# A change to a kernel

A Trainium2 kernel in raw Bass. Each change is traced through the code before it is run; then its result is given, and at the end why.

## The inputs

From the reference program:

~~~python
D_MODEL = 1024
BATCH = 1
SEQ = 512
DEPTH = 1
DEC_BATCH = 8
DEC_SEQ = 8
PAST_LEN = 4096
PAGE_SIZE = 128
N_BRANCH = 4
BR_WIDTH = D_MODEL // 2
SGU_GROUPS = 4
SGU_CHUNK = 128
SGU_GDIM = BR_WIDTH // SGU_GROUPS
LRU_HEADS = 4
LRU_HDIM = BR_WIDTH // LRU_HEADS
CONV_W = 4
LRU_C = 8.0
POOL_WINDOWS = (2, 4, 8, 16)
POOL_GROUPS = len(POOL_WINDOWS)
POOL_GDIM = BR_WIDTH // POOL_GROUPS
POOL_BUF = max(POOL_WINDOWS) - 1
HG_HEADS = 4
HG_DK = BR_WIDTH // HG_HEADS
HG_DV = BR_WIDTH // HG_HEADS
HG_CHUNK = 64
N_MEM = 256
X_HEADS = 4
X_HDIM = D_MODEL // X_HEADS
N_EXPERTS = 16
N_GROUPS = 4
EXPERTS_PER_GROUP = N_EXPERTS // N_GROUPS
TOP_K = 2
D_EXPERT = D_MODEL // 2
DN_ALPHA = (2 * DEPTH) ** 0.25
DN_BETA = (8 * DEPTH) ** -0.25
LN_EPS = 1e-5
RMS_EPS = 1e-6
SPLIT_POINTS = tuple(BR_WIDTH * k for k in range(1, 10))
IN_WIDTH = 9 * BR_WIDTH + N_BRANCH * D_MODEL
kernel_name = 'hybrid_gated_sgu_rglru_pool_hgrn2_moe_step'
~~~

The reference program's inputs, by name, type and shape:

~~~text
x_prompt: float32 [1, 512, 1024]
x_sample: float32 [8, 8, 1024]
mem_prompt: float32 [1, 256, 1024]
cache_mem_k: float32 [1, 8, 256, 4, 256]
cache_mem_v: float32 [1, 8, 256, 4, 256]
state_conv: float32 [1, 8, 3, 512]
state_rglru: float32 [1, 8, 512]
state_pool: float32 [1, 8, 15, 512]
state_hgrn: float32 [1, 8, 4, 128, 128]
ln_in_g: float32 [1024]
ln_in_b: float32 [1024]
w_in: float32 [1, 1024, 8704]
b_in: float32 [1, 8704]
sgu_ln_g: float32 [1, 512]
sgu_ln_b: float32 [1, 512]
sgu_w: float32 [1, 4, 128, 128]
sgu_b: float32 [1, 4, 128]
conv_w: float32 [1, 4, 512]
conv_b: float32 [1, 512]
lru_wr: float32 [1, 4, 128, 128]
lru_br: float32 [1, 512]
lru_wi: float32 [1, 4, 128, 128]
lru_bi: float32 [1, 512]
lru_lambda: float32 [1, 512]
pool_w: float32 [1, 4, 128, 128]
pool_b: float32 [1, 512]
pool_scale: float32 [1, 512]
hgrn_lb: float32 [1, 512]
hgrn_norm_g: float32 [1, 128]
w_branch: float32 [1, 4, 512, 1024]
w_out: float32 [1, 1024, 1024]
x_wq: float32 [1, 1024, 1024]
x_wk: float32 [1, 1024, 1024]
x_wv: float32 [1, 1024, 1024]
x_wo: float32 [1, 1024, 1024]
ln_g: float32 [1, 3, 1024]
ln_b: float32 [1, 3, 1024]
router_w: float32 [1024, 16]
router_b: float32 [16]
e_wg: float32 [1, 16, 1024, 512]
e_wu: float32 [1, 16, 1024, 512]
e_wd: float32 [1, 16, 512, 1024]
~~~

## The kernel

This version passes the check below. Parts that the changes do not touch are left out, as marked.

~~~python
from contextlib import ExitStack
import numpy as np
import concourse.bass as bass
from concourse import mybir
F32 = mybir.dt.float32
F32R = mybir.dt.float32r
I32 = mybir.dt.int32
ALU = mybir.AluOpType
ACT = mybir.ActivationFunctionType
AX = mybir.AxisListType.X
D = 1024
W = 512
TP = 512
NSEQ, LSEQ = 8, 8
TS = NSEQ * LSEQ
T = TP + TS
P = 128
KD = D // P
KW = W // P
TILES = [P] * (TP // P) + [TS]
NT = len(TILES)
HALF = T // 2
# ... lines 23 to 25 left out
NE, NG, EPG, DE = 16, 4, 4, 512
ALPHA = 2.0 ** 0.25
LN_EPS, RMS_EPS = 1e-5, 1e-6
# ... lines 29 to 31 left out
LEVELS = (64, 32, 16, 8, 4, 2, 1)
SLOT = 2048
ITEMS = TP // P + NSEQ
PEEL = 4
MOE_T = 24
SPARE = MOE_T - NE
RAW, HIS, LEAD = 10, 5, 4
GU, GV, GY, GX, GC, GQ, GF, GI, GO, GZ = range(10)
PAR_BIN = 0
# ... lines 41 to 45 left out
C_ID, C_ONE, C_TRI, C_STRI, C_MASK = 0, 128, 256, 384, 512
# ... lines 47 to 50 left out
C_N = C_RC + 4 * 16
# ... lines 52 to 76 left out
def psum_schedule():
    uses, count = {}, [0] * 8
    def add(name, bank):
        uses[name] = (bank, count[bank])
        count[bank] += 1
# ... lines 82 to 135 left out
        low(f"att{t}b")
        add(f"zT{t}a", 4 + 2 * t % 3)
        add(f"zT{t}b", 4 + (2 * t + 1) % 3)
# ... lines 139 to 144 stand in the diff
    return uses, merge_base
def query_units():
    return [(c, 2 * m + half) for half in range(2) for c in range(4) for m in range(2)]
def expert_steps():
    steps, pieces = [("x", 0)], []
# ... lines 150 to 171 left out
def mixer_steps():
# ... lines 173 to 177 left out
    for h in range(1, KW):
        at = 15 * h - 13
# ... lines 180 to 182 left out
    weight = {"prep": 5, "keys": 2, "out": 2, "norm": 3}
# ... lines 184 to 299 left out
    slots = [2, RING, RING + 1, RING + 2, 0, 1, 3, RING + 3, 4, 5, 2, 3]
# ... lines 301 to 308 left out
Z_RAW, Z_HI = 4, 3
RING = 6
STEP = 256
def trunk(nc, x_p, x_s, mem, ck, cv, st_conv, st_h, st_pool, st_hg, ln_in_g, ln_in_b, w_in, b_in, sgu_g, sgu_b_ln,
# ... lines 313 to 315 left out
    uses, merge_base = psum_schedule()
    moe_steps, pieces = expert_steps()
# ... lines 318 to 327 left out
    x2_d = nc.dram_tensor("x2_scratch", (T, D), F32, kind="Internal").ap()
    ys_d = nc.dram_tensor("expert_rows", (MOE_T * P, D), F32, kind="Internal").ap()
    with ExitStack() as ctx:
        base = 16512
        def place(name, at, shape, dtype=F32):
            size = int(np.prod(shape[1:]))
            assert base + 4 * (at + size) <= 229344, name
            return nc.alloc_sbuf_tensor_at(name, shape, dtype, offset=base + 4 * at, align_bytes=4)
        def sem(name):
            return ctx.enter_context(nc.semaphore(name))
# ... lines 338 to 360 left out
        lnb = place("lnb", 36864, [P, D])
        s_old = place("s_old", 35840, [P, NSEQ, P])
        s_new = place("s_new", 36864, [P, NSEQ, P])
        cst = place("cst", 37888, [P, C_N])
# ... lines 365 to 402 left out
        small = place("small", 53164, [P, 44])
# ... lines 404 to 426 left out
        xg = place("xg", 10240, [P, 2, D])
        xgT_hi = place("xgT_hi", 12288, [P, KD, P], F32R)
        xgT_lo = place("xgT_lo", 13312, [P, KD, P], F32R)
        y_out = place("y_out", 14336, [P, 2, D])
        hs = place("hs", 16384, [P, DE])
        hT_hi = place("hT_hi", 52160, [P, 4, P], F32R)
# ... lines 433 to 441 stand in the diff
        cols = place("cols", 42424, [P, 12, 20])
        ints = place("ints", 42664, [P, 5, 8], I32)
        eid = place("eid", 42704, [P, SPARE], I32)
        eidf = place("eidf", 42728, [P, SPARE])
# ... lines 446 to 452 stand in the diff
        places = place("places", 30704, [P, P])
        tile_starts = place("tile_starts", 30832, [P, MOE_T])
        tile_numbers = place("tile_numbers", 30856, [P, MOE_T])
        slots = place("slots", 30880, [P, 2 * NT])
        slot_tiles = place("slot_tiles", 30896, [P, 2 * NT])
        tokens = place("tokens", 30912, [P, 2 * NT])
        bank = [ctx.enter_context(nc.psum_tensor(f"bank{b}", [P, 512], F32)) for b in range(8)]
        full = [sem(f"bank{b}_full") for b in range(8)]
        free = [sem(f"bank{b}_free") for b in range(8)]
# ... lines 462 to 464 left out
        def acquire(eng, name):
            b, n = uses[name]
            if n:
                eng.wait_ge(free[b], n)
            return bank[b], full[b]
        def loop_wait(eng, semaphore, value):
            eng.wait_ge(semaphore, value)
            eng.sem_inc(passed, 1)
# ... lines 473 to 501 left out
        def arrived(eng, name):
            b, n = uses[name]
            eng.wait_ge(full[b], n + 1)
            return bank[b], free[b]
# ... lines 506 to 512 left out
        ln_var, ln_std, ln_out = sem("norm_variance"), sem("norm_deviation"), sem("norm_written")
# ... lines 514 to 548 left out
        x2_stored, rt_landed, rt_logit, rt_chosen, rt_slots, rt_eid = (
            sem("x2_stored"), sem("router_inputs_landed"), sem("router_scores"), sem("experts_chosen"),
            sem("slots_written"), sem("tile_experts"))
        hot_ready, xg_landed = sem("slot_table_one_hots"), [sem("rows0_gathered"), sem("rows1_gathered")]
        ys_stored, ya_landed = [sem("expert_rows0_stored"), sem("expert_rows1_stored")], [sem(f"later_rows{t}_gathered") for t in range(NT)]
        w_landed = [sem(f"expert_weights{k}_landed") for k in range(RAW)]
        count_ready = sem("count_constants_ready")
        w_hi_done, w_lo_done, w_first = sem("expert_weights_hi"), sem("expert_weights_lo"), sem("first_halves_used")
        x_hi_out, h_hi_out = sem("expert_rows_hi"), sem("hidden_rows_hi")
        spare_landed, spare_rows, spare_stored = sem("spare_weights_landed"), sem("spare_rows_gathered"), sem("spare_rows_stored")
        def piece_used(eng, n):
            kind, e, part = pieces[n]
            if kind == "d" or part:
                b, use = uses[{"g": f"eG{e}", "u": f"eU{e}", "d": f"eY{chr(39) * part}{e}"}[kind]]
                eng.wait_ge(full[b], use + 1)
# ... lines 564 to 574 stand in the diff
        rows_filled = sem("unused_tiles_filled")
        PAR_LOADS, RAW_LOADS, SMALL_LOADS = 9, 4 + NSEQ, 3
        block = ctx.enter_context(nc.Block())
        @block.sync
        def _(sp):
            def load_x(t):
                src = x_p[0, P * t:P * t + P, :] if t < NT - 1 else x_s.rearrange("b t d -> (b t) d")
                sp.dma_start(x_tok[0:TILES[t], t, :], src).then_inc(x_in[t], 16)
            def slot_free(n):
                if chunks[n][3]:
                    b, use = uses[chunks[n][3]]
                    sp.wait_ge(full[b], use + 1)
            def load(n, parts):
                slot_free(n)
                for dst, src in parts:
                    sp.dma_start(dst, src).then_inc(landed[chunks[n][1]], 16)
# ... lines 591 to 594 left out
            for n, name in enumerate(z_chunks):
                if 1 <= n <= 3:
                    load_x(n)
                if n >= Z_RAW:
                    b, use = uses[z_last[z_chunks[n - Z_RAW]]]
# ... lines 600 to 611 left out
            def merge_load(wait, i, d):
                if isinstance(i, int) and 8 * i + d < 2:
                    b, use = uses[f"v{NT - 1}_{d}"]
# ... lines 615 to 635 left out
            def store_rows(e):
                for name in (f"eY{e}", f"eY'{e}"):
                    b, use = uses[name]
                    sp.wait_ge(free[b], use + 1)
                sp.dma_start(ys_d[P * e:P * e + P, :], y_out[:, e % 2, :]).then_inc(ys_stored[e % 2], 16)
            for n, (kind, e, part) in enumerate(pieces):
                if n >= RAW:
                    piece_used(sp, n - RAW)
                elif n < 4:
                    b, use = uses[f"O{ITEMS - 1}"]
                    sp.wait_ge(full[b], use + 1)
                else:
                    b, use = uses[f"att{NT - 1}b"]
                    sp.wait_ge(full[b], use + 1)
                sp.dma_start(w_raw[n % RAW][:], piece_source(kind, e, part)).then_inc(w_landed[n % RAW], 16)
# ... lines 651 to 664 stand in the diff
                    with sp.If(used > i):
                        b, use = uses[f"eY'{NE + i - 1}"]
                        sp.wait_ge(full[b], use + 1)
                        e = sp.value_load(eid[0:1, i:i + 1], min_val=0, max_val=NE - 1)
                        for k in range(6):
                            if k >= 4:
                                src = e_wd[0, bass.ds(e, 1), :, 512 * (k % 2):512 * (k % 2) + 512].rearrange("a (k p) n -> p (a k) n", p=P)
                            else:
                                w = (e_wg, e_wu)[k // 2][0, bass.ds(e, 1)].rearrange("a (p k) n -> p (a k) n", p=P)
                                src = w[:, 4 * (k % 2):4 * (k % 2) + 4, :]
                            sp.dma_start(w_raw[k][:], src).then_inc(spare_landed, 16)
# ... lines 676 to 682 stand in the diff
                dst = y_p[0, P * t:P * t + P, :] if t < NT - 1 else y_s.rearrange("b t d -> (b t) d")
                sp.dma_start(dst, x_tok[0:TILES[t], t, :]).then_inc(y_stored, 16)
            sp.wait_ge(y_stored, 16 * NT)
        @block.scalar
        def _(act):
            seen = [0]
            def link(ins):
                seen[0] += 1
                ins.then_inc(act_step, 1)
                act.wait_ge(act_step, seen[0])
            def copy_out(name, dst, cols, rows=P):
                ps, fr = arrived(act, name)
                act.activation(dst, ps[0:rows, cols[0]:cols[1]] if len(dst.shape) == 2 else
                               ps[0:rows, cols[0]:cols[1]].rearrange("p (a b) -> p a b", a=dst.shape[1]),
                               ACT.Copy).then_inc(fr, 1)
            act.dma_start(lng[:], ln_in_g.unsqueeze(0).broadcast_to([P, D])).then_inc(ld_first, 16)
            act.dma_start(lnb[:], ln_in_b.unsqueeze(0).broadcast_to([P, D])).then_inc(ld_first, 16)
            act.dma_start(cst[:, C_ID:C_ID + P], cst_in[:, C_ID:C_ID + P]).then_inc(ld_cst, 16)
# ... lines 701 to 705 left out
            def z_out(step):
# ... lines 707 to 714 left out
                col = {"u": GU, "yg": GY, "xb": GX, "c": GC, "q": GQ, "f": GF, "go": GO}[g] * KW + j
                b = pc[:, col:col + 1]
                fn = {"yg": ACT.Gelu_apprx_tanh, "q": ACT.Silu, "go": ACT.Silu}.get(g, ACT.Identity)
                at = half * HALF
                if g == "xb":
                    if half == 0:
                        act.activation(xpad[:, j, 3:3 + HALF], ps[:, 0:HALF], fn, bias=b).then_inc(fr, 1)
                    else:
                        act.activation(xpad[:, j, 3 + HALF:3 + TP], ps[:, 0:PH], fn, bias=b)
                        dst = xpad[:, j, 3 + TP:].rearrange("p (b t) -> p b t", b=NSEQ)[:, :, 3:]
# ... lines 725 to 732 left out
            def released(eng, name):
                b, n = uses[name]
                eng.wait_ge(free[b], n + 1)
# ... lines 736 to 978 left out
            act.activation(count_cst[:, 1, :], cst[:, C_ONE:C_ONE + P], ACT.Copy).then_inc(count_ready, 1)
# ... lines 980 to 991 left out
            act.activation(rsc[0:TS, 0, NE * (NT - 1):], ps[0:TS, NE * (NT - 1):NE * NT], ACT.Sigmoid).then_inc(fr, 1)
            weights_hi(1)
            weights_hi(2)
            weights_hi(3)
            act.wait_ge(x2_stored, 16 * NT)
# ... lines 997 to 1002 stand in the diff
                    b, use = uses[f"eH{e - 1}"]
                    act.wait_ge(full[b], use + 1)
                act.activation(hs[:], ps[:, :], ACT.Silu).then_inc(fr, 1)
            for what, n in moe_steps:
                if what == "w":
                    kind, e, part = pieces[n]
                    if n + LEAD < len(pieces):
                        weights_hi(n + LEAD)
                    if (kind, e, part) == ("g", 0, 1):
                        gated(0)
                    if kind == "d":
# ... lines 1014 to 1019 stand in the diff
                        ps, _ = arrived(act, f"eX{chr(39) * s}{n}")
                        act.activation(xgT_hi[:, 4 * s:4 * s + 4, :], ps[:, :].rearrange("p (a b) -> p a b", a=4),
                                       ACT.Copy).then_inc(x_hi_out, 1)
                else:
                    ps, _ = arrived(act, f"eH{n}")
                    act.activation(hT_hi[:], ps[:, :].rearrange("p (a b) -> p a b", a=4), ACT.Copy).then_inc(h_hi_out, 1)
# ... lines 1026 to 1028 left out
            with act.If(used > 0):
                for i in range(SPARE):
                    with act.If(used > i):
                        copy_out(f"eX{NE + i}", spare_xT[:, 0:4, :], (0, 512))
# ... lines 1033 to 1049 stand in the diff
                link(act.activation(sums[:, 1:2], sums[:, 1:2], ACT.Copy, scale=-1.0 / D))
                link(act.activation(mean, sums[:, 0:1], ACT.Identity, bias=sums[:, 1:2], scale=-1.0 / D))
                for s in range(2):
                    link(act.activation(spare, bank[sum_banks[t][s]][0:rows, :], ACT.Square, bias=mean, accum_out=squares[:, s:s + 1]))
                link(act.activation(squares[:, 1:2], squares[:, 1:2], ACT.Identity, bias=small[0:rows, 37:38], scale=1.0 / D))
                act.activation(std, squares[:, 0:1], ACT.Sqrt, bias=squares[:, 1:2], scale=1.0 / D).then_inc(act_mean, 1)
            for t in range(NT):
# ... lines 1057 to 1065 stand in the diff
            def mm(out, lhsT, rhs, start, stop):
                return pe.matmul(out, lhsT, rhs, start=start, stop=stop)
            def three(out, x_hi, x_lo, w_hi, w_lo, start, stop):
                mm(out, x_hi, w_hi, start, False)
                mm(out, x_hi, w_lo, False, False)
                return mm(out, x_lo, w_hi, False, stop)
            def released(name):
                b, n = uses[name]
                pe.wait_ge(free[b], n + 1)
# ... lines 1075 to 1471 left out
            router(NT - 1).then_inc(full[uses["rt"][0]], 1)
            pe.wait_ge(rt_chosen, 1)
            pe.wait_ge(count_ready, 1)
# ... lines 1475 to 1479 left out
            mm(ps[:, NE * NT:NE * (NT + 1)], count_cst[0:TS, 1, :], chosen_r[0:TS, NE * (NT - 1):NE * NT], False, True).then_inc(fu, 1)
            pe.wait_ge(hot_ready, 1)
            ps, fu = acquire(pe, "tab")
            for j in range(2 * NT):
# ... lines 1484 to 1495 stand in the diff
                pe.wait_ge(free[b], use + 1)
                ps, fu = acquire(pe, f"eH{t}")
                for e in range(4):
                    m = pe.transpose(ps[:, P * e:P * e + P], hs[:, P * e:P * e + P], ident)
                m.then_inc(fu, 1)
# ... lines 1501 to 1508 stand in the diff
                    pe.wait_ge(w_lo_done, n + 1)
                    hi, lo = w_hi[n % HIS], w_lo[n % RAW]
                    if kind == "d":
# ... lines 1512 to 1525 left out
                    m.then_inc(fu if part else w_first, 1)
            used = tiles_used(pe)
            with pe.If(used > 0):
                for i in range(SPARE):
# ... lines 1530 to 1536 stand in the diff
                        for g, name in enumerate(("eG", "eU")):
                            ps, fu = acquire(pe, f"{name}{t}")
                            for k in range(KD):
                                m = mm(ps[:, :], spare_xT[:, k, :], w_raw[2 * g + k // 4][:, k % 4, :], k == 0, k == KD - 1)
# ... lines 1541 to 1543 left out
                        for s in range(2):
                            ps, fu = acquire(pe, f"eY{chr(39) * s}{t}")
                            for k in range(KW):
                                m = mm(ps[:, :], spare_hT[:, k, :], w_raw[4 + s][:, k, :], k == 0, k == KW - 1)
                            m.then_inc(fu, 1)
# ... lines 1549 to 1578 stand in the diff
            def link(ins):
                seen[0] += 1
                ins.then_inc(dve_step, 1)
                dve.wait_ge(dve_step, seen[0])
            def released(name):
                b, n = uses[name]
                dve.wait_ge(free[b], n + 1)
            n_ln = [0]
            def norm_stats(x, rows):
                o = 16 * (n_ln[0] % 2)
                size = x.shape[-1]
                pieces = size // 512
                for k in range(pieces):
                    ins = dve.bn_stats(small[0:rows, o + 6 * k:o + 6 * k + 6], x[:, 512 * k:512 * k + 512])
                    link(ins)
                link(dve.bn_aggr(small[0:rows, o + 12:o + 14], small[0:rows, o:o + 6 * pieces]))
                dve.tensor_scalar(small[0:rows, o + 14:o + 15], small[0:rows, o + 13:o + 14], LN_EPS, None,
                                  ALU.add).then_inc(ln_var, 1)
# ... lines 1597 to 1926 left out
            def tile_of(t):
                return x_tok[0:TILES[t], t, :]
# ... lines 1929 to 2080 left out
            dve.tensor_copy(table[:, 0:MOE_T], ps[:, 0:MOE_T]).then_inc(fr, 1)
# ... lines 2082 to 2088 left out
            link(dve.tensor_tensor(arr["weight"], arr["score"], arr["chosen"], ALU.mult))
# ... lines 2090 to 2096 left out
            link(dve.tensor_reduce(col["wa"][:, 0:NT], by(arr["scratch"], NE), AX, ALU.add))
            link(dve.tensor_tensor(arr["scratch"], arr["combine"], arr["scratch"], ALU.subtract))
            link(dve.tensor_reduce(col["wb"][:, 0:NT], by(arr["scratch"], NE), AX, ALU.add))
# ... lines 2100 to 2111 stand in the diff
                    if n + LEAD < len(pieces):
# ... lines 2113 to 2127 stand in the diff
                        dve.wait_ge(x_hi_out, 2 * n + s + 1)
# ... lines 2129 to 2138 stand in the diff
                    with dve.If(used > i):
                        ps, fr = arrived(dve, f"eX'{NE + i}")
# ... lines 2141 to 2188 stand in the diff
            def link(ins):
                rounded[0] += 1
                ins.then_inc(pool_step, 1)
                pool.wait_ge(pool_step, rounded[0])
            def rows_of(ap):
                return ap.unsqueeze(0).broadcast_to([P, ap.shape[0]])
            def load_rows(dst, src, s=None):
                pool.dma_start(dst, rows_of(src)).then_inc(s or ld_rows, 16)
            pool.memset(raw_sb[0:TS], 0.0).then_inc(zeroed, 1)
# ... lines 2198 to 2201 left out
            at = 0
            for src in (b_in_rows, conv_w[0].rearrange("k (c p) -> (k c) p", p=P),
                        *(v.rearrange("a (c p) -> (a c) p", p=P) for v in (conv_b, lru_br, lru_bi, lru_lam, pool_b, pool_s)),
                        norm_g):
                pool.dma_start(par[at:at + src.shape[0], :], src).then_inc(ld_par, 16)
# ... lines 2207 to 2214 left out
            def released(name):
                b, n = uses[name]
                pool.wait_ge(free[b], n + 1)
# ... lines 2218 to 2361 left out
            def load_memory(n, values):
                item = loads[n]
                kset = attention_item(item)[2]
                if (n, values) in q_before:
                    b, use = uses[q_before[n, values]]
                    pool.wait_ge(full[b], use + 1)
                if n >= 3 - values:
                    before = loads[n - 2] if n > 2 else 3
                    b, use = uses[("O3b" if before == 3 else f"O{before}") if values else f"KT{loads[n - 3]}_3"]
# ... lines 2371 to 2375 left out
                dst, landed_kv = ((kv_k, k_landed), (kv_v, v_landed))[values]
                pool.dma_start(dst[kset][:], src.rearrange("(m p) h d -> p m (h d)", p=P)).then_inc(landed_kv[kset], 16)
            for c in range(2):
# ... lines 2379 to 2382 left out
                for k in range(KD):
                    ins = pool.tensor_copy(wx_hi[c][:, k], raw[:, k])
                link(ins)
                for k in range(KD):
                    ins = pool.tensor_tensor(wx_lo[c][:, k], raw[:, k], wx_hi[c][:, k].bitcast(F32), ALU.subtract)
                ins.then_inc(wq_lo_done, 1)
# ... lines 2389 to 2402 left out
            link(pool.memset(table[:, MOE_T:], 0))
            for t in range(NT):
                pool.wait_ge(ln_out, 2 * NT + t + 1)
                pool.dma_start(x2_d[P * t:P * t + TILES[t], :], x_tok[0:TILES[t], t, :]).then_inc(x2_stored, 16)
# ... lines 2407 to 2469 stand in the diff
        "state_hgrn", "ln_in_g", "ln_in_b", "w_in", "b_in", "sgu_ln_g", "sgu_ln_b", "sgu_w", "sgu_b", "conv_w", "conv_b",
        "lru_wr", "lru_br", "lru_wi", "lru_bi", "lru_lambda", "pool_w", "pool_b", "pool_scale", "hgrn_norm_g",
# ... lines 2472 to 2493 left out
~~~

## The check

Each version is built for the chip and then run in the instruction-level simulator with its race detector on. The run must end, and the outputs must be finite and agree with the reference within bounds. A version can fail by a data race, a semaphore race, a deadlock, NaN or inf, wrong values, a read of memory that it has not written, or a refusal by the build. The simulator fills memory that was never written with NaN and refuses most reads of bytes that still belong to an earlier tile.

## Change 1, to the kernel above

~~~diff
--- before.py
+++ after.py
@@ -139,6 +139,8 @@
     add("rt", 7)
     add("pos", 4)
     add("tab", 5)
+    for name, b in (("oh0", 6), ("oh1", 7), ("oh2", 4), ("sw", 7)):
+        add(name, b)
     for t in range(MOE_T):
         for name, b in (("eG", 0), ("eU", 1), ("eX", 2), ("eX'", 3), ("eH", 4), ("eY", 5), ("eY'", 6)):
             add(f"{name}{t}", b)
@@ -433,9 +435,20 @@
         hT_lo = place("hT_lo", 30976, [P, 4, P], F32R)
         spare_xT = place("spare_xT", 12288, [P, KD, P])
         spare_hT = place("spare_hT", 52160, [P, 4, P])
-        ya = [place(f"ya{t}", at, [P, D]) for t, at in enumerate((49088, 50112, 51136, 11264, 40640))]
+        ya = [place(f"ya{t}", at, [P, D]) for t, at in enumerate((49088, 50112, 51136, 29184, 40640))]
         yb = [place(f"yb{t}", 25088 + D * t if t < NT - 1 else 48064, [P, D]) for t in range(NT)]
-        pair_diag = place("pair_diag", 29184, [P, 1 + 2 * NT, P])
+        y_hi_last = place("last_rows_hi", 14336, [P, 2, D], F32R)
+        y_lo_last = place("last_rows_lo", 10240, [P, 2, D], F32R)
+        spare_xg = place("spare_xg", 0, [P, D])
+        spare_y = place("spare_y", 1024, [P, D])
+        picks = place("last_tiles_picked", 14336, [P, 2 * NT, 2, P], F32R)
+        hot_last = place("last_tiles_one_hot", 38400, [P, 2 * T], F32R)
+        hot_col = place("hot_col", 39680, [P, 2 * NT, MOE_T], F32R)
+        w_split = place("pair_weights_split", 39920, [P, 2, 2, NT], F32R)
+        w_last = place("last_tiles_weights", 39940, [P, 2 * NT, 4], F32R)
+        slot_w = place("slot_weights", 39980, [P, 4])
+        w_rows = place("pair_weights", 39984, [P, 2, 2 * NT])
+        fin = place("final_statistics", 40520, [P, NT, 16])
         rsc = place("rsc", 40640, [P, 17, NT * NE])
         c2 = place("c2", 42000, [P, C2_N])
         rbias = place("rbias", 42408, [P, NE])
@@ -446,7 +459,6 @@
         used_tiles = place("used_tiles", 42816, [P, 1], I32)
         table = place("table", 42752, [P, MOE_T + 2], I32)
         hot_row = place("hot_row", 29184, [P, 2 * NT, P], F32R)
-        hot_col = place("hot_col", 30464, [P, 2 * NT, MOE_T], F32R)
         hot_scratch = place("hot_scratch", 30464, [P, 2 * NT, MOE_T])
         count_cst = place("count_constants", 30976, [P, 2, P], F32R)
         chosen_r = place("chosen_r", 31232, [P, NE * (NT + 1)], F32R)
@@ -564,11 +576,11 @@
             else:
                 eng.wait_ge(w_first, sum(1 for k, _, p in pieces[:n + 1] if k != "d" and p == 0))
         yb_landed = [sem(f"earlier_rows{t}_gathered") for t in range(NT)]
-        diag_ready, sum_full, sum_free = sem("pair_diagonals"), sem("expert_sums_full"), sem("expert_sums_free")
+        slot_weighted, sum_full, sum_free = sem("slot_weights"), sem("expert_sums_full"), sem("expert_sums_free")
         BY_ACT = (1, 3, 4)
         act_mean = sem("final_means")
         rows_scaled, terms_added = sem("token_rows_scaled"), sem("ready_by_vector")
-        FIRST_PASS = P * (NE - 3)
+        STORED = P * (NE - 2)
         last_written, y_stored = sem("last_norm_written"), sem("y_stored")
         sum_banks = [(0, 1), (2, 3), (4, 7), (5, 6), (0, 1)]
         ld_first = sem("first_norm_rows_landed")
@@ -651,14 +663,7 @@
                 before = n - RAW - 3
                 if before >= 0 and pieces[before][0] == "d" and pieces[before][2] == 1:
                     store_rows(pieces[before][1])
-            for e in range(NE - 3, NE - 1):
-                store_rows(e)
-            e = NE - 1
-            for s, name in enumerate((f"eY{e}", f"eY'{e}")):
-                b, use = uses[name]
-                sp.wait_ge(free[b], use + 1)
-                half = slice(512 * s, 512 * s + 512)
-                sp.dma_start(ys_d[P * e:P * e + P, half], y_out[:, e % 2, half]).then_inc(ys_stored[e % 2], 16)
+            store_rows(NE - 3)
             used = tiles_used(sp)
             with sp.If(used > 0):
                 for i in range(SPARE):
@@ -676,7 +681,7 @@
                         for name in (f"eY{NE + i}", f"eY'{NE + i}"):
                             b, use = uses[name]
                             sp.wait_ge(free[b], use + 1)
-                        sp.dma_start(ys_d[P * (NE + i):P * (NE + i) + P, :], y_out[:, 0, :]).then_inc(spare_stored, 16)
+                        sp.dma_start(ys_d[P * (NE + i):P * (NE + i) + P, :], spare_y[:]).then_inc(spare_stored, 16)
                     sp.sem_inc(passed, 1)
             for t in range(NT):
                 sp.wait_ge(last_written, t + 1)
@@ -997,6 +1002,16 @@
             for t in range(NT):
                 rows = x_tok[0:TILES[t], t, :]
                 act.activation(rows, rows, ACT.Copy, scale=ALPHA).then_inc(rows_scaled, 1)
+            act.wait_ge(hot_ready, 1)
+            for j in range(2 * NT):
+                for k in range(2):
+                    ins = act.activation(picks[:, j, k, :], cst[:, C_ID:C_ID + P], ACT.Copy,
+                                         scale=hot_scratch[:, j, NE - 2 + k:NE - 1 + k])
+            ins.then_inc(count_ready, 1)
+            for n in range(3):
+                size = 512 if n < 2 else 2 * TS
+                ps, fr = arrived(act, f"oh{n}")
+                act.activation(hot_last[:, 512 * n:512 * n + size], ps[:, 0:size], ACT.Copy).then_inc(fr, 1)
             def gated(e):
                 ps, fr = arrived(act, f"eG{e}")
                 if e:
@@ -1014,6 +1029,11 @@
                         ps, fr = arrived(act, f"eY{chr(39) * part}{e}")
                         if e >= 2 and part == 0:
                             act.wait_ge(ys_stored[e % 2], 16 * (e // 2))
+                        if e >= NE - 2:
+                            act.wait_ge(slot_weighted, 2)
+                            act.activation(y_hi_last[:, e - NE + 2, 512 * part:512 * part + 512], ps[:, :], ACT.Copy,
+                                           scale=slot_w[:, e - NE + 2:e - NE + 3]).then_inc(x_hi_out, 1)
+                            continue
                         act.activation(y_out[:, e % 2, 512 * part:512 * part + 512], ps[:, :], ACT.Copy).then_inc(fr, 1)
                 elif what == "x":
                     for s in range(2):
@@ -1033,17 +1053,14 @@
                         gated(NE + i)
                         copy_out(f"eH{NE + i}", spare_hT[:], (0, 512))
                         ps, fr = arrived(act, f"eY{NE + i}")
-                        act.wait_ge(ys_stored[0], 16 * (NE // 2))
                         if i:
                             act.wait_ge(spare_stored, 16 * i)
-                        act.activation(y_out[:, 0, 0:512], ps[:, :], ACT.Copy).then_inc(fr, 1)
+                        act.activation(spare_y[:, 0:512], ps[:, :], ACT.Copy).then_inc(fr, 1)
                     act.sem_inc(passed, 1)
             def act_statistics(t):
-                rows, o = TILES[t], 16 * (t % 2)
-                sums, mean, squares, std = (small[0:rows, o + a:o + b] for a, b in ((0, 2), (12, 13), (4, 6), (15, 16)))
+                rows = TILES[t]
+                sums, mean, squares, std = (fin[0:rows, t, a:b] for a, b in ((0, 2), (12, 13), (4, 6), (15, 16)))
                 spare = hs[0:rows, :]
-                if t > 1:
-                    act.wait_ge(last_written, t - 1)
                 for s in range(2):
                     act.wait_ge(sum_full, 2 * t + s + 1)
                     link(act.activation(spare, bank[sum_banks[t][s]][0:rows, :], ACT.Copy, accum_out=sums[:, s:s + 1]))
@@ -1057,9 +1074,9 @@
                 if t in BY_ACT:
                     act_statistics(t)
                 else:
-                    rows, o = TILES[t], 16 * (t % 2)
+                    rows = TILES[t]
                     act.wait_ge(ln_var, n_ln + 2 * NT + sum(1 for u in range(t) if u not in BY_ACT) + 1)
-                    act.activation(small[0:rows, o + 15:o + 16], small[0:rows, o + 14:o + 15], ACT.Sqrt).then_inc(ln_std, 1)
+                    act.activation(fin[0:rows, t, 15:16], fin[0:rows, t, 14:15], ACT.Sqrt).then_inc(ln_std, 1)
         @block.tensor
         def _(pe):
             ident = cst[:, C_ID:C_ID + P]
@@ -1484,12 +1501,29 @@
                 rows = TILES[j % NT]
                 m = mm(ps[:, 0:MOE_T], hot_row[0:rows, j, :], hot_col[0:rows, j, :], j == 0, j == 2 * NT - 1)
             m.then_inc(fu, 1)
-            def turn_gathered(t, u):
+            pe.wait_ge(count_ready, 2)
+            for t in range(NT):
+                rows = TILES[t]
+                if t % 2 == 0:
+                    ps, fu = acquire(pe, f"oh{t // 2}")
+                for j in (t, t + NT):
+                    m = mm(ps[:, 256 * (t % 2):256 * (t % 2) + 2 * rows].rearrange("p (k r) -> p k r", k=2), hot_row[0:rows, j, :],
+                           picks[0:rows, j, :, 0:rows], j == t, j != t)
+                if t % 2 or t == NT - 1:
+                    m.then_inc(fu, 1)
+            def last_weights():
+                pe.wait_ge(slot_weighted, 1)
+                ps, fu = acquire(pe, "sw")
+                for j in range(2 * NT):
+                    rows = TILES[j % NT]
+                    m = mm(ps[:, 0:4], hot_row[0:rows, j, :], w_last[0:rows, j, :], j == 0, j == 2 * NT - 1)
+                m.then_inc(fu, 1)
+            def turn_gathered(t, source):
                 for s in range(2):
                     ps, fu = acquire(pe, f"eX{chr(39) * s}{t}")
                     for e in range(4):
                         c = 4 * s + e
-                        m = pe.transpose(ps[:, P * e:P * e + P], xg[:, u, c:D:KD], ident)
+                        m = pe.transpose(ps[:, P * e:P * e + P], source[:, c:D:KD], ident)
                     m.then_inc(fu, 1)
             def turn_hidden(t):
                 b, use = uses[f"eU{t}"]
@@ -1501,8 +1535,10 @@
             for what, n in moe_steps:
                 if what == "x":
                     pe.wait_ge(xg_landed[n % 2], 16 * (n // 2 + 1))
-                    turn_gathered(n, n % 2)
+                    turn_gathered(n, xg[:, n % 2])
                 elif what == "h":
+                    if n == 0:
+                        last_weights()
                     turn_hidden(n)
                 else:
                     kind, e, part = pieces[n]
@@ -1530,7 +1566,7 @@
                     t = NE + i
                     with pe.If(used > i):
                         pe.wait_ge(spare_rows, 16 * (i + 1))
-                        turn_gathered(t, 0)
+                        turn_gathered(t, spare_xg)
                         released(f"eX{t}")
                         released(f"eX'{t}")
                         pe.wait_ge(spare_landed, 96 * (i + 1))
@@ -1549,30 +1585,33 @@
                         released(f"eY{t}")
                         released(f"eY'{t}")
                     pe.sem_inc(passed, 1)
+                pe.wait_ge(terms_added, 2 * NT + 3)
             def summed(t, s, weights, rows_of_pair, start, stop):
                 rows = TILES[t]
-                return mm(bank[sum_banks[t][s]][0:rows, :], weights[0:rows, 0:rows],
-                          rows_of_pair[0:rows, 512 * s:512 * s + 512], start, stop)
-            def first_terms(t):
-                if t == 3:
-                    released(f"eY{NE - 1}")
-                    released(f"eY'{NE - 1}")
+                depth = P if not start else rows
+                return mm(bank[sum_banks[t][s]][0:rows, :], weights[0:depth, 0:rows],
+                          rows_of_pair[0:depth, 512 * s:512 * s + 512], start, stop)
+            def last_terms(t):
+                rows = TILES[t]
                 if t == 4:
                     pe.wait_ge(sum_free, 1)
                 pe.wait_ge(terms_added, NT + 2 + t + 1)
                 for s in range(2):
                     summed(t, s, cst[:, C_ID:C_ID + P], x_tok[:, t, :], True, False)
-            for t in range(3):
-                first_terms(t)
-            pe.wait_ge(diag_ready, NT)
+                for s in range(2):
+                    for k in range(2):
+                        hot = hot_last[:, 256 * t + rows * k:256 * t + rows * k + rows]
+                        summed(t, s, hot, y_hi_last[:, k, :], False, False)
+                        m = summed(t, s, hot, y_lo_last[:, k, :], False, k == 1)
+                    m.then_inc(sum_full, 1)
+            released("sw")
+            for n in range(3):
+                released(f"oh{n}")
+            for e in (NE - 2, NE - 1):
+                released(f"eY{e}")
+                released(f"eY'{e}")
             for t in range(NT):
-                if t == NT - 1:
-                    first_terms(t)
-                pe.wait_ge(ya_landed[t], 32)
-                for s in range(2):
-                    summed(t, s, pair_diag[:, t, :], ya[t][:], False, True).then_inc(sum_full, 1)
-                if t == 0:
-                    first_terms(3)
+                last_terms(t)
         @block.vector
         def _(dve):
             seen = [0]
@@ -2100,12 +2139,32 @@
             link(dve.tensor_scalar(slots[:], slots[:], -1.0, None, ALU.add))
             dve.tensor_copy(ints[:, 0, 0:NT], slots[:, 0:NT])
             dve.tensor_copy(ints[:, 1, 0:NT], slots[:, NT:]).then_inc(rt_slots, 1)
+            pair_w = cols[:, 9:11, 0:NT]
+            by_pair = slots[:].rearrange("p (a t) -> p a t", a=2)
+            dve.scalar_tensor_tensor(w_rows[:, 0].rearrange("p (a t) -> p a t", a=2), by_pair, float(STORED), pair_w, ALU.is_lt, ALU.mult)
+            dve.scalar_tensor_tensor(w_rows[:, 1].rearrange("p (a t) -> p a t", a=2), by_pair, float(P * NE), pair_w, ALU.is_ge, ALU.mult)
+            link(dve.tensor_copy(w_split[:, 0], pair_w))
+            link(dve.tensor_tensor(w_split[:, 1], pair_w, w_split[:, 0].bitcast(F32), ALU.subtract))
+            picked = hot_scratch[:, :, NE - 2:NE]
+            for k in range(2):
+                w = w_split[:, k].rearrange("p a t -> p (a t)").bitcast(F32)
+                ins = dve.tensor_tensor(w_last[:, :, 2 * k:2 * k + 2], picked, w.unsqueeze(2).to_broadcast([P, 2 * NT, 2]), ALU.mult)
+            ins.then_inc(slot_weighted, 1)
             weights_lo(3)
             dve.wait_ge(x2_stored, 16 * NT)
             def times_up(t):
                 ps, fr = arrived(dve, f"eU{t}")
                 released(f"eG{t}")
                 dve.tensor_tensor(hs[:], hs[:], ps[:, :], ALU.mult).then_inc(fr, 1)
+            def add_rows(t, y, weight):
+                rows, x = TILES[t], tile_of(t)
+                return dve.scalar_tensor_tensor(x, y[0:rows, :], weight[0:rows], x, ALU.mult, ALU.add)
+            def stored_terms(t):
+                dve.wait_ge(rows_scaled, t + 1)
+                dve.wait_ge(ya_landed[t], 16)
+                link(add_rows(t, ya[t], w_rows[:, 0, t:t + 1]))
+                dve.wait_ge(yb_landed[t], 16)
+                add_rows(t, yb[t], w_rows[:, 0, NT + t:NT + t + 1]).then_inc(terms_added, 1)
             for what, n in moe_steps:
                 if what == "w":
                     kind, e, part = pieces[n]
@@ -2113,15 +2172,19 @@
                         weights_lo(n + LEAD)
                     if (kind, part) == ("u", 1):
                         times_up(e)
-                    if kind == "d" and part:
-                        if e < NT:
-                            ident = cst[:, C_ID:C_ID + P]
-                            dve.tensor_scalar(pair_diag[:, e, :], ident, col["wa"][:, e:e + 1], None, ALU.mult).then_inc(diag_ready, 1)
-                            if e == 0:
-                                link(dve.tensor_scalar(slot_tiles[:], slots[:], float(FIRST_PASS), float(P * 4 * NE), ALU.is_lt, ALU.mult))
-                                link(dve.tensor_tensor(slots[:], slots[:], slot_tiles[:], ALU.add))
-                                dve.tensor_copy(ints[:, 2, 0:NT], slots[:, 0:NT])
-                                dve.tensor_copy(ints[:, 3, 0:NT], slots[:, NT:]).then_inc(rt_slots, 1)
+                        if e == NE - 1:
+                            stored_terms(0)
+                    if kind == "d" and e >= NE - 2:
+                        k, half = e - NE + 2, slice(512 * part, 512 * part + 512)
+                        ps, fr = arrived(dve, f"eY{chr(39) * part}{e}")
+                        dve.wait_ge(x_hi_out, 2 * NE + 2 * k + part + 1)
+                        dve.scalar_tensor_tensor(y_lo_last[:, k, half], ps[:, :], slot_w[:, k:k + 1], y_hi_last[:, k, half].bitcast(F32),
+                                                 ALU.mult, ALU.subtract).then_inc(fr, 1)
+                    if (kind, e, part) == ("d", 0, 1):
+                        link(dve.tensor_scalar(slot_tiles[:], slots[:], float(P * NE), float(P * 4 * NE), ALU.is_lt, ALU.mult))
+                        link(dve.tensor_tensor(slots[:], slots[:], slot_tiles[:], ALU.add))
+                        dve.tensor_copy(ints[:, 2, 0:NT], slots[:, 0:NT])
+                        dve.tensor_copy(ints[:, 3, 0:NT], slots[:, NT:]).then_inc(rt_slots, 1)
                 elif what == "x":
                     for s in range(2):
                         ps, fr = arrived(dve, f"eX{chr(39) * s}{n}")
@@ -2129,10 +2192,21 @@
                         dve.tensor_tensor(xgT_lo[:, 4 * s:4 * s + 4, :], ps[:, :].rearrange("p (a b) -> p a b", a=4),
                                           xgT_hi[:, 4 * s:4 * s + 4, :].bitcast(F32), ALU.subtract).then_inc(fr, 1)
                 else:
+                    if n == 0:
+                        ps, fr = arrived(dve, "sw")
+                        link(dve.tensor_copy(slot_w[:, 2:4], ps[:, 2:4]))
+                        dve.tensor_tensor(slot_w[:, 0:2], ps[:, 0:2], slot_w[:, 2:4], ALU.add).then_inc(fr, 1)
+                        dve.wait_ge(fr, uses["sw"][1] + 1)
+                        dve.sem_inc(slot_weighted, 1)
                     ps, fr = arrived(dve, f"eH{n}")
                     dve.wait_ge(h_hi_out, n + 1)
                     dve.tensor_tensor(hT_lo[:], ps[:, :].rearrange("p (a b) -> p a b", a=4), hT_hi[:].bitcast(F32),
                                       ALU.subtract).then_inc(fr, 1)
+                    if n == NE - 1:
+                        stored_terms(1)
+                        stored_terms(2)
+            stored_terms(3)
+            stored_terms(4)
             used = tiles_used(dve)
             with dve.If(used > 0):
                 for i in range(SPARE):
@@ -2141,48 +2215,44 @@
                         dve.tensor_copy(spare_xT[:, 4:8, :], ps[:, :].rearrange("p (a b) -> p a b", a=4)).then_inc(fr, 1)
                         times_up(NE + i)
                         ps, fr = arrived(dve, f"eY'{NE + i}")
-                        dve.wait_ge(ys_stored[0], 16 * (NE // 2))
                         if i:
                             dve.wait_ge(spare_stored, 16 * i)
-                        dve.tensor_copy(y_out[:, 0, 512:1024], ps[:, :]).then_inc(fr, 1)
+                        dve.tensor_copy(spare_y[:, 512:1024], ps[:, :]).then_inc(fr, 1)
                     dve.sem_inc(passed, 1)
+                dve.wait_ge(terms_added, 2 * NT + 2)
                 for t in range(NT):
-                    dve.wait_ge(yb_landed[t], 48)
-            def earlier_term(t):
-                rows = TILES[t]
-                dve.wait_ge(yb_landed[t], 32)
-                x = tile_of(t)
-                dve.scalar_tensor_tensor(x, yb[t][0:rows, :], col["wb"][0:rows, t:t + 1], x, ALU.mult, ALU.add).then_inc(terms_added, 1)
-            dve.wait_ge(rows_scaled, NT)
-            for t in range(NT):
-                earlier_term(t)
+                    dve.wait_ge(ya_landed[t], 32)
+                    link(add_rows(t, ya[t], w_rows[:, 1, t:t + 1]))
+                    dve.wait_ge(yb_landed[t], 32)
+                    link(add_rows(t, yb[t], w_rows[:, 1, NT + t:NT + t + 1]))
+                dve.sem_inc(terms_added, 1)
             dve.wait_ge(ld_rows, 144)
             first = n_ln[0]
             for t in range(NT + 1):
                 if t < NT and t not in BY_ACT:
-                    rows, o = TILES[t], 16 * (t % 2)
+                    rows = TILES[t]
+                    f = fin[0:rows, t]
                     for s in range(2):
                         dve.wait_ge(sum_full, 2 * t + s + 1)
-                        link(dve.bn_stats(small[0:rows, o + 6 * s:o + 6 * s + 6], bank[sum_banks[t][s]][0:rows, :]))
-                    link(dve.bn_aggr(small[0:rows, o + 12:o + 14], small[0:rows, o:o + 12]))
-                    dve.tensor_scalar(small[0:rows, o + 14:o + 15], small[0:rows, o + 13:o + 14], LN_EPS, None,
-                                      ALU.add).then_inc(ln_var, 1)
+                        link(dve.bn_stats(f[:, 6 * s:6 * s + 6], bank[sum_banks[t][s]][0:rows, :]))
+                    link(dve.bn_aggr(f[:, 12:14], f[:, 0:12]))
+                    dve.tensor_scalar(f[:, 14:15], f[:, 13:14], LN_EPS, None, ALU.add).then_inc(ln_var, 1)
                     n_ln[0] += 1
                 if t:
                     u, rows, x = t - 1, TILES[t - 1], tile_of(t - 1)
-                    o = 16 * (u % 2)
+                    f = fin[0:rows, u]
                     if u in BY_ACT:
                         dve.wait_ge(act_mean, sum(1 for v in BY_ACT if v <= u))
                     for s in range(2):
                         half = slice(512 * s, 512 * s + 512)
-                        ins = dve.scalar_tensor_tensor(x[:, half], bank[sum_banks[u][s]][0:rows, :], small[0:rows, o + 12:o + 13],
+                        ins = dve.scalar_tensor_tensor(x[:, half], bank[sum_banks[u][s]][0:rows, :], f[:, 12:13],
                                                        lng[0:rows, half], ALU.add if u in BY_ACT else ALU.subtract, ALU.mult)
                     ins.then_inc(sum_free, 1)
                     dve.wait_ge(sum_free, t)
                     if u not in BY_ACT:
                         dve.wait_ge(ln_std, first + sum(1 for v in range(t) if v not in BY_ACT))
-                    link(dve.reciprocal(small[0:rows, o + 14:o + 15], small[0:rows, o + 15:o + 16]))
-                    dve.scalar_tensor_tensor(x, x, small[0:rows, o + 14:o + 15], lnb[0:rows], ALU.mult, ALU.add).then_inc(last_written, 1)
+                    link(dve.reciprocal(f[:, 14:15], f[:, 15:16]))
+                    dve.scalar_tensor_tensor(x, x, f[:, 14:15], lnb[0:rows], ALU.mult, ALU.add).then_inc(last_written, 1)
         @block.gpsimd
         def _(pool):
             rounded = [0]
@@ -2407,63 +2477,48 @@
             pool.wait_ge(ln_out, 3 * NT)
             load_rows(lng[:], ln_g[0, 2])
             load_rows(lnb[:], ln_b[0, 2])
-            def gather(t, u):
-                return pool.indirect_dma_start(xg[:, u, :], None, x2_d, bass.IndirectOffsetOnAxis(ap=table[:, t:t + 1], axis=0))
+            def gather(t, dst):
+                return pool.indirect_dma_start(dst[:], None, x2_d, bass.IndirectOffsetOnAxis(ap=table[:, t:t + 1], axis=0))
             released("tab")
             pool.wait_ge(x2_stored, 16 * NT)
             for e in range(2):
-                gather(e, e).then_inc(xg_landed[e], 16)
+                gather(e, xg[:, e, :]).then_inc(xg_landed[e], 16)
             for what, n in moe_steps:
                 if what == "x" and n + 2 < NE:
                     b, use = uses[f"eX'{n}"]
                     pool.wait_ge(full[b], use + 1)
-                    gather(n + 2, n % 2).then_inc(xg_landed[n % 2], 16)
+                    gather(n + 2, xg[:, n % 2, :]).then_inc(xg_landed[n % 2], 16)
             def gather_pairs(t, y, k, end):
                 rows = TILES[t]
                 return pool.indirect_dma_start(y[0:rows, :], None, ys_d[0:end], bass.IndirectOffsetOnAxis(ap=ints[0:rows, k, t:t + 1], axis=0),
                                                bounds_check=end - 1, oob_is_err=False)
-            ALL = P * MOE_T
-            pool.wait_ge(rt_slots, 2)
-            pool.wait_ge(ys_stored[0], 16 * (NE // 2 - 1))
-            pool.wait_ge(ys_stored[1], 16 * (NE // 2 - 2))
-            gather_pairs(4, ya[4], 0, FIRST_PASS).then_inc(ya_landed[4], 16)
-            b, use = uses[f"eX'{NE - 1}"]
-            pool.wait_ge(full[b], use + 1)
-            gather_pairs(3, ya[3], 0, FIRST_PASS).then_inc(ya_landed[3], 16)
-            piece_used(pool, pieces.index(("d", NE - 3, 0)))
-            for t in range(2):
-                gather_pairs(t, yb[t], 1, FIRST_PASS).then_inc(yb_landed[t], 16)
+            pool.wait_ge(rt_slots, 1)
+            for k in range(2):
+                pool.wait_ge(ys_stored[k], 16 * (NE // 2 - 1))
             piece_used(pool, pieces.index(("d", NE - 3, 1)))
-            for t in range(2, 4):
-                gather_pairs(t, yb[t], 1, FIRST_PASS).then_inc(yb_landed[t], 16)
-            piece_used(pool, pieces.index(("g", NE - 1, 0)))
-            gather_pairs(4, yb[4], 1, FIRST_PASS).then_inc(yb_landed[4], 16)
-            gather_pairs(0, ya[0], 0, FIRST_PASS).then_inc(ya_landed[0], 16)
-            piece_used(pool, pieces.index(("g", NE - 1, 1)))
-            for t in (1, 2):
-                gather_pairs(t, ya[t], 0, FIRST_PASS).then_inc(ya_landed[t], 16)
-            pool.wait_ge(ys_stored[1], 16 * (NE // 2 - 1))
-            pool.wait_ge(ys_stored[0], 16 * (NE // 2))
+            for k in range(2):
+                piece_used(pool, pieces.index(("g", NE - 1, k)))
+            released("sw")
             for t in range(NT):
-                pool.wait_ge(yb_landed[t], 16)
-                gather_pairs(t, yb[t], 3, P * (NE - 1)).then_inc(yb_landed[t], 16)
+                gather_pairs(t, ya[t], 0, STORED).then_inc(ya_landed[t], 16)
+                gather_pairs(t, yb[t], 1, STORED).then_inc(yb_landed[t], 16)
             used = tiles_used(pool)
             with pool.If(used > 0):
+                pool.wait_ge(rt_slots, 2)
                 for i in range(SPARE):
                     with pool.If(used > i):
                         b, use = uses[f"eX'{NE + i - 1}"]
                         pool.wait_ge(full[b], use + 1)
-                        gather(NE + i, 0).then_inc(spare_rows, 16)
+                        piece_used(pool, pieces.index(("d", NE - 1, 1)))
+                        gather(NE + i, spare_xg).then_inc(spare_rows, 16)
                         pool.wait_ge(spare_stored, 16 * (i + 1))
                     pool.sem_inc(passed, 1)
-                pool.wait_ge(ys_stored[1], 16 * (NE // 2 + 1))
+                pool.wait_ge(terms_added, 2 * NT + 2)
                 for t in range(NT):
-                    pool.wait_ge(yb_landed[t], 32)
-                    gather_pairs(t, yb[t], 1, ALL).then_inc(yb_landed[t], 16)
-            pool.wait_ge(ys_stored[1], 16 * (NE // 2 + 1))
-            for t in range(NT):
-                pool.wait_ge(ya_landed[t], 16)
-                gather_pairs(t, ya[t], 2, ALL).then_inc(ya_landed[t], 16)
+                    pool.wait_ge(ya_landed[t], 16)
+                    gather_pairs(t, ya[t], 2, P * MOE_T).then_inc(ya_landed[t], 16)
+                    pool.wait_ge(yb_landed[t], 16)
+                    gather_pairs(t, yb[t], 3, P * MOE_T).then_inc(yb_landed[t], 16)
             pool.wait_ge(out_stored, 16 * 7)
             pool.wait_ge(hg_stored, 32 * KW)
 _INS = ["x_prompt", "x_sample", "mem_prompt", "cache_mem_k", "cache_mem_v", "state_conv", "state_rglru", "state_pool",
~~~

### Trace

1. The diff in order.
- psum_schedule adds "oh0" (bank 6), "oh1" (7), "oh2" (4) and "sw" (7) after "tab".
- Placement: ya[3] moves to word 29184. hot_col moves to 39680. New buffers are y_hi_last, y_lo_last, picks, hot_last, w_split, w_last, slot_w, w_rows, fin, spare_xg and spare_y. pair_diag goes.
- `diag_ready` becomes `slot_weighted`; FIRST_PASS becomes STORED = 128*14 = 1792.
- SP stores expert 13 last, and spare tiles leave from spare_y.
- ACT writes picks and hot_last, scales tiles 14 and 15 into y_hi_last, and puts statistics in fin.
- PE gains "oh" and "sw" products and sums tiles 14 and 15 through one-hots.
- DVE makes the weights and y_lo_last, and adds stored rows on the vector side.
- Pool gathers each pair once, and again only if spare tiles are used.

2. Placement in words. picks is 14336 + 10*2*128 = 16896, over y_out (14336..16384) and hs (16384..16896). ACT alone writes hs and y_out first, after `arrived(act, f"oh{n}")` for all n, so PE has read picks by then. hot_last is 38400..39552, beyond the first 512 constants (37888..38400), so identity, ones and triangles survive. hot_col 39680..39920, w_split ..39940, w_last ..39980, slot_w ..39984, w_rows 39984..40004 and fin 40520..40600 do not overlap one another or rsc at 40640. Later constants in that range cannot be seen in late use; ACT writes hot_last only after `act.wait_ge(x2_stored, 16 * NT)`.

3. Does hot_scratch still hold the tile one-hot? It used to share 30464 with hot_col; now hot_col is elsewhere, so the scratch is no longer overwritten there. The lines that fill it are left out. ACT reads it after hot_ready, and ya[3] ends at 30208, below it.

4. The "oh" products. t=0: bank 6, columns 0..255, j=0 start, j=5 stop. t=1: columns 256..511, j=1 start. The Trainium skill's PSUM page says `first_mm` clears bits over the bank, not data; group 0 has already finished, so it loses nothing. t=4: bank 4, columns 0..127, rows = 64, copied as size 2*TS = 128 to hot_last 1024..1151. last_terms reads 256*4 + 64*k, width 64, which matches. Bank 7: "oh1" then "sw", in schedule order and PE order; each has one free increment (ACT, then DVE). PE waits count_ready 2, the second increment being picks. ACT reaches that after x2_stored, which does not need PE's "oh" work.

5. Weights. `pair_w = cols[:, 9:11, 0:NT]` follows linked reductions; that indices 9 and 10 are wa and wb is not printed. w_split's two writes are linked, and w_last flattens (a t), so j = a*5 + t agrees with hot_row. "sw" gives [place, 4]: high parts in 0:2, low in 2:4. DVE copies 2:4 to SBUF, links, then adds PSUM 0:2 to it: one PSUM tensor input, legal. It waits on the free count, then raises slot_weighted to 2. ACT waits 2 before slot_w is its scale. No gap there.

6. Can x_hi_out be met by the wrong increment? The x steps give 32, and tiles 14 and 15 give 33..36. That needs x15 before the d14 step. The old Pool code waited for eX'15, then for the d13 pieces. It also placed the yb and ya gathers after d13 and g15 with no later load of those slots, so d13 and g15 lie in the last ten pieces; that implies an order d13, g15, u15, d14, d15. x15 must precede g15, so d14 comes later. The step list itself is left out, but the printed waits fit.

7. y_hi_last slots equal y_out slots. For e=14, ACT waits ys_stored[0] >= 112, seven stores (0..12 even). For e=15, ys_stored[1] >= 112 covers 13. SP's loop reaches piece 82 of 96, storing to expert 12, then `store_rows(NE - 3)` adds 13. y_lo_last lies over xg; both slots' transposes are over after x15. ACT's `continue` drops its free increment, and DVE's subtraction supplies it, after waiting on ACT's y_hi_last write. One increment per use, and the two engines do not read the bank together.

8. Does DVE stall for ever in stored_terms(0)? It runs at step (u,15,1). Pool's gathers need both ys_stored at 112, eY'13 full, g15 pieces used and "sw" free. These need SP, ACT's d13 copies and PE to g15, whose low weights DVE finished LEAD pieces earlier. None needs DVE past u15, so there is no cycle. h15 then takes tiles 1 and 2; 3 and 4 follow the loop.

9. Rows skipped by the bounds check keep old bytes, and DVE multiplies them by zero weight. Are those bytes ever NaN? The Pool waits tie yb0..3, yb4, ya0, ya1, ya2 to weight slots used by d13 and g15, so they hold finite weight parts. ya3 lies over hot_row, already written; `released("sw")` also orders its last reader. ya4 covers rsc's first 12.8 arrays, rows 0..63; which arrays were written is left out, so this one stays a small risk.

10. Weights against slots: w_rows[:,0] takes slots < 1792, tiles 14 and 15 go through hot_last, w_rows[:,1] takes slots >= 2048. These partition the slots. slots is altered only at (d,0,1), after w_rows is formed.

11. The spare branch. y_hi_last and y_lo_last must survive: spare_xg and spare_y sit at 0..2048, and Pool waits for ("d", 15, 1) before the gather. Spare weights use w_raw 0..5, away from the slots that ya and yb occupy. The second gathers wait terms_added 2*NT+2; DVE waits landed 32, links its sums and raises 2*NT+3, for which PE waits. The three engines agree.

12. Final sums. Banks 0..3 were drained before PE's d15 work, 4 through eH15, 7 through `released("sw")`, 5 and 6 through the eY waits, and t=4 waits sum_free. The identity product uses 64 rows at t=4; the hot products use depth P, all written. terms_added NT+2+t+1 matches five vector increments. fin gives each tile its own statistics, so the removed last_written wait has nothing left to protect.

13. Weighing: no certain fault was met. The riskiest new access is DVE's zero-weighted read of skipped ya and yb rows; `piece_used(pool, pieces.index(("g", NE - 1, k)))` and the d13 wait show finite weights there, with ya4 the part resting on unseen lines. A pass is forecast; NaN is the leading alternative.

Verdict before the run: it passes the check (chance of passing: 77 in 100).

### Result

The version deadlocked.

~~~text
DeadlockException: Deadlock detected!
simulate(): machine quiescent with 8 timeline(s) still parked — deadlock:
  Core 0: DVE waits for an instruction of its own.
  The program has branches, so an instruction said to be still to come may never run.
  Core 0: DVE is stuck at I-15101 (EventSemaphore, just before kernel.py:2237): vector_step (Sem146) is 265 and must be >= 275. DVE I-15102 (BNStats, kernel.py:2237) would add 1, but comes 1 instruction after this wait, on the same engine; 9 more instructions would add to it.
  Core 0: PL is stuck at I-16593 (EventSemaphore): barrier_Pool_Activation_PE_DVE_SP_gather (Sem96) is 0 and must be >= 4. SP I-16590 (Drain, just after kernel.py:689) would add 1, but comes 6 instructions after I-1035, where SP is stuck; 3 more instructions would add to it.
  Core 0: ACT is stuck at I-2776 (Activation, kernel.py:1079): norm_variance (Sem148) is 20 and must be >= 21. DVE I-15106 (TensorScalarPtr, kernel.py:2239) would add 1, but comes 3 instructions after I-15101, where DVE is stuck; 1 more instruction would add to it.
  Core 0: SP is stuck at I-1035 (DMACopy, kernel.py:689): last_norm_written (Sem252) is 0 and must be >= 1. DVE I-15113 (TensorScalarPtr, kernel.py:2255) would add 1, but comes 8 instructions after I-15101, where DVE is stuck; 4 more instructions would add to it.
  ... the rest is left out
~~~

## Trying a fix

DVE's own line decides: `vector_step` is 265 and the wait wants 275. `link` raises the Python counter `seen[0]` while the program is built, but the semaphore only when the instruction runs. The change put two `link(add_rows(...))` in the `NT` loop under `dve.If(used > 0)`: 2*5 = 10 increments, counted even when the branch is skipped. The first final `bn_stats` brought 265 where 275 was counted. The ACT and SP lines, for `norm_variance` and `last_norm_written`, follow from it. A repair must order each tile's two additions, and finish them before PE reads, without touching `seen` in the branch unless the skipped path makes up the count. `terms_added` serves: DVE has waited for 2*NT+2 there, and PE's later wait for it stands in its own branch. No other printed conditional body uses `link`.

~~~diff
--- before.py
+++ after.py
@@ -1586,5 +1586,5 @@
                         released(f"eY'{t}")
                     pe.sem_inc(passed, 1)
-                pe.wait_ge(terms_added, 2 * NT + 3)
+                pe.wait_ge(terms_added, 4 * NT + 2)
             def summed(t, s, weights, rows_of_pair, start, stop):
                 rows = TILES[t]
@@ -2223,8 +2223,9 @@
                 for t in range(NT):
                     dve.wait_ge(ya_landed[t], 32)
-                    link(add_rows(t, ya[t], w_rows[:, 1, t:t + 1]))
+                    add_rows(t, ya[t], w_rows[:, 1, t:t + 1]).then_inc(terms_added, 1)
+                    dve.wait_ge(terms_added, 2 * NT + 2 + 2 * t + 1)
                     dve.wait_ge(yb_landed[t], 32)
-                    link(add_rows(t, yb[t], w_rows[:, 1, NT + t:NT + t + 1]))
-                dve.sem_inc(terms_added, 1)
+                    add_rows(t, yb[t], w_rows[:, 1, NT + t:NT + t + 1]).then_inc(terms_added, 1)
+                    dve.wait_ge(terms_added, 2 * NT + 2 + 2 * t + 2)
             dve.wait_ge(ld_rows, 144)
             first = n_ln[0]
~~~

With the branch skipped, `seen[0]` and `vector_step` agree again. With it taken, `terms_added` goes from 12 to 22, each addition is awaited before the next, and PE waits for 22 = 4*NT+2. Pool's wait for 12 comes before the gathers that these additions need. No space is used. The run had already reached the final statistics, so what remains is mostly the last norms and the comparison, where a hidden value fault could still show. Chance of passing: 88 in 100.

The patched version passed the check.

The pass confirms that the build-time count again fits the skipped branch. The first run skipped that branch, so the new additions, their waits and PE's wait for 22 were likely not executed by the passing run; nothing was run on a chip. The patch cures the fault. It keeps the order that the links gave, including the wait after each `yb` addition, which the next tile's separate rows do not need.

## Why change 1 failed

A Python counter advances when a line is traced, a semaphore when its instruction runs; a helper that ties the two is safe where each traced line runs once. On a path that skips one, it fails at the next wait on that semaphore unless the path makes up the count. Before the change this branch held no `link`, so skipping it left the two equal.

The failing version would hang on a chip too whenever the branch is skipped (not run): the Trainium skill's page on debugging hangs names unsatisfiable semaphore waits as a cause.

The trace in hindsight. Step 11 went wrong. It recorded that DVE "links its sums and raises 2*NT+3" and closed with "The three engines agree", assuming the branch is taken. It checked only the semaphores exchanged between engines and did not follow `dve_step` along the path where `used` is 0. DVE's `def link(ins):` and the indentation of the two links under `with dve.If(used > 0):` are both printed, so the stall on a path that skips the branch could be found before any run. The lines that compute `used` are left out, so that this run skips it is known from the count of 265.

Step 12 passed the later `bn_stats` lines without asking what value their link waits for. Step 13's "no certain fault was met" fell with this, and its NaN alternative was not what the run met.

Step 2's "ACT alone writes hs and y_out first" holds: `times_up` on DVE writes `hs` as well, but only after ACT's `gated` write.

To carry over. When a change adds a self-synchronising helper inside a runtime branch, check whether its counter advances at build time, and trace the skipped path to the next wait on the same semaphore.
